# Two gated attention layers with projections and a final normalisation

A Trainium2 kernel in Tile, and a series of changes to it. Each change is traced through the code, then its result is given.

The kernel records every engine call in a `Plan` and keeps, for each tile, the accesses made to it; `record` derives data waits (`deps`) and pure ordering edges (`order`) from them. `order` then runs a list-scheduling model over the five engines, and `emit` issues the calls in the sequence that the model started them. Weights are loaded by SP into `raw` tiles and split by ACT and DVE into high and low float32r parts; TensorE forms projections, scores, transposes and products in PSUM banks of the tags `acc`, `s`, `t` and `pv`, and ACT and DVE evacuate them and, with GpSimd, finish them. A tile's first access waits for all accesses of the tile `bufs` places earlier in its ring and follows the first access of its predecessor, and every other access follows the tile's own first access.

## The inputs

The reference program's inputs, by name, type and shape:

~~~text
x: float32 [1, 256, 2048]
positions: int32 [1, 256]
norm_w: float32 [2, 2048]
final_norm_w: float32 [2048]
a_w_in: float32 [1, 2048, 4608]
a_sinks: float32 [1, 32]
a_w_out: float32 [1, 2048, 2048]
b_w_in: float32 [1, 2048, 5728]
b_cmp_k_pos: float32 [1, 32, 64]
b_cmp_k_w1: float32 [1, 2048, 256]
b_cmp_k_w2: float32 [1, 256, 64]
b_cmp_v_pos: float32 [1, 32, 64]
b_cmp_v_w1: float32 [1, 2048, 256]
b_cmp_v_w2: float32 [1, 256, 64]
b_w_out: float32 [1, 2048, 2048]
c_w_in: float32 [0, 2048, 8192]
c_conv_w: float32 [0, 3, 2048]
c_w_out: float32 [0, 2048, 2048]
~~~

## The kernel

This version passes the check below. Parts that the changes do not touch are left out, as marked.

~~~python
import heapq
import math
from collections import deque
from contextlib import ExitStack
import numpy as np
import concourse.bass as bass
import concourse.tile as tile
from concourse import mybir
from concourse._compat import with_exitstack
F32 = mybir.dt.float32
F32R = mybir.dt.float32r
I32 = mybir.dt.int32
AF = mybir.ActivationFunctionType
OP = mybir.AluOpType
AX = mybir.AxisListType
P = 128
D = 2048
KT = D // P
NT = 2
S = NT * P
NG = 4
HPG = 8
HD = 64
NB = 512
EPS = 1e-5
NEG = -3.0e38
FIRST, LAST = 1 << 20, -(1 << 20)
FLOOR = -1.0e38
NC_CMP = 15
CH = 256
KEYS_B = 2 * S + 16
INV_FREQ = [1.0, 0.1939227432012558, 0.03760603070259094, 0.007292664609849453,
            0.0014142135623842478, 0.00027424818836152554, 5.3182957344688475e-05,
            1.0313385246263351e-05]
MAGIC = 12582912.0
TWO_PI = (6.28125, 0.0019350051879882812, 3.019916050561733e-07)
def _sliced_shape(shape, idx):
    idx = idx if isinstance(idx, tuple) else (idx,)
    out, box, d = [], [], 0
    for i in idx:
        if i is None:
            out.append(1)
            continue
# ... lines 44 to 52 left out
def _rearranged_shape(shape, pattern, kw):
    def parse(side):
        groups, cur = [], None
        for tok in side.replace("(", " ( ").replace(")", " ) ").split():
            if tok == "(":
                cur = []
            elif tok == ")":
                groups.append(cur)
                cur = None
            elif cur is None:
                groups.append([tok])
            else:
# ... lines 65 to 68 left out
    for group, n in zip(lhs, shape):
        free = [a for a in group if a not in size]
        known = math.prod(size[a] for a in group if a in size)
        for a in free:
            size[a] = n // known
    return tuple(math.prod(size[a] for a in g) for g in rhs)
class View:
    def __init__(self, base, steps, shape, dtype, box):
        self.base, self.steps, self.shape, self.dtype, self.box = base, steps, tuple(shape), dtype, box
    def _with(self, step, shape=None, dtype=None, box=None):
        return View(self.base, self.steps + (step,), shape or self.shape, dtype or self.dtype, box or self.box)
    def __getitem__(self, idx):
        shape, box = _sliced_shape(self.shape, idx)
        return self._with(lambda a: a[idx], shape, box=None if self.steps else box)
    def rearrange(self, pattern, **kw):
        return self._with(lambda a: a.rearrange(pattern, **kw), _rearranged_shape(self.shape, pattern, kw))
    def bitcast(self, dt):
        return self._with(lambda a: a.bitcast(dt), dtype=dt)
    def to_broadcast(self, shape):
        return self._with(lambda a: a.to_broadcast(shape), shape)
    def strides(self, ap):
        return self._with(lambda a: bass.AP(tensor=a.tensor, offset=a.offset, ap=[a.ap[0]] + ap),
                          (self.shape[0],) + tuple(n for _, n in ap))
    def resolve(self):
        a = self.base.real()
        for step in self.steps:
            a = step(a)
        return a
class Tile(View):
    def __init__(self, plan, pool, shape, dtype, tag, name, bufs, psum):
        super().__init__(self, (), shape, dtype, None)
        self.pool, self.tag, self.name, self.bufs, self.psum = pool, tag, name, bufs, psum
        self.accesses, self.tile, self.left, self.made = [], None, 0, False
        ring = plan.rings.setdefault((id(pool), tag), [])
        self.before = ring[-1] if ring else None
        self.old = ring[-bufs] if len(ring) >= bufs else None
        ring.append(self)
    def real(self):
        if not self.made:
            if self.before is not None:
                self.before.real()
            self.made = True
            self.tile = self.pool.tile(list(self.shape), self.dtype, tag=self.tag, name=self.name, bufs=self.bufs)
        return self.tile
class Ring:
    def __init__(self, plan, pool, psum=False):
        self.plan, self.pool, self.psum = plan, pool, psum
    def tile(self, shape, dtype, name, tag=None, bufs=1):
        return Tile(self.plan, self.pool, shape, dtype, tag or name, name, bufs, self.psum)
class Engine:
    def __init__(self, plan, name, real):
        self.plan, self.name, self.real = plan, name, real
    def __getattr__(self, method):
        return lambda *args, **kw: self.plan.record(self, method, args, kw)
class Op:
    pass
def _overlap(a, b):
    return a is None or b is None or all(x[0] < y[1] and y[0] < x[1] for x, y in zip(a, b))
def _price(eng, method, args, kw, out, ins):
    n = math.prod(out.shape[1:]) if out is not None else 0
    if eng == "PE":
        lhs = args[1] if len(args) > 1 else kw["lhsT"]
        r = lhs.dtype == F32R
        if method == "transpose":
            return (out.shape[-1] * (1 if r else 2) / 2.4 + 2, 0)
        if r:
            return (max(n, 256) / 2.4 + 2, 0)
        return (n * (4 if out.shape[0] > 64 else 2) / 2.4 + 2, 0)
    if method == "dma_start":
        return (1050 if eng == "POOL" else 60, 2200)
    ptrs = sum(isinstance(kw.get(k), View) for k in ("scale", "bias", "scalar", "scalar1"))
    ptrs += sum(isinstance(a, View) and math.prod(a.shape[1:]) == 1 and n > 2 for a in args[1:])
    psum = any(v.base.psum for v in ins)
    if eng == "ACT":
        return (0.833 * n + (51 if psum else 93) + 93 * ptrs + (93 if "accum_out" in kw else 0), 0)
    if eng == "DVE":
        fast = method in ("tensor_copy", "tensor_scalar") and not psum
        m = max(n, *(math.prod(v.shape[1:]) for v in ins)) if ins else n / 2
        return ((0.52 if fast else 1.042) * m + 69 + 61 * ptrs + 10, 0)
    return (1.667 * n + 185 + (300 if kw.get("op") == OP.pow else 0), 0)
class Plan:
    LATENCY = {"PE": 220, "ACT": 150, "DVE": 150, "POOL": 150, "SP": 0}
    SLACK = {"PE": 0, "ACT": 0, "DVE": 0, "POOL": 0, "SP": 0}
    BYTES_NS = 350.0
    def __init__(self):
        self.rings, self.ops, self.early = {}, [], 0
    def record(self, eng, method, args, kw):
        operands = list(enumerate(args)) + list(kw.items())
        outs = [a for n, a in operands if isinstance(a, View) and n in (0, "out", "accum_out")]
        ins = [a for n, a in operands if isinstance(a, View) and n not in (0, "out", "accum_out")]
        op = Op()
        op.i, op.eng, op.early = len(self.ops), eng.name, self.early
        op.deps, op.order = set(), set()
        def emit():
            def real(a):
                return a.resolve() if isinstance(a, View) else a
            return getattr(eng.real, method)(*[real(a) for a in args], **{k: real(a) for k, a in kw.items()})
        op.emit = emit
        for vs, writes in ((ins, False), (outs, True)):
            for v in vs:
                b = v.base
                if not b.accesses:
                    if b.before is not None and b.before.accesses:
                        op.order.add(b.before.accesses[0][0])
                else:
                    op.order.add(b.accesses[0][0])
                for j, box, wrote, who in b.accesses:
                    if ((writes or wrote) and _overlap(v.box, box)) or (b.psum and who != eng.name):
                        op.deps.add(j)
        for vs, writes in ((ins, False), (outs, True)):
            for v in vs:
                v.base.accesses.append((op.i, v.box, writes, eng.name))
        op.bases = {id(v.base): v.base for v in ins + outs}.values()
        for b in op.bases:
            b.left += 1
        op.deps.discard(op.i)
        op.order.discard(op.i)
        big = [v for v in outs if v is not kw.get("accum_out")]
        op.cost, op.tail = _price(eng.name, method, args, kw, big[0] if big else None, ins)
        op.bytes = 0
        if method == "dma_start":
            v = (outs + ins)[0]
            op.bytes = 4 * math.prod(v.shape)
        self.ops.append(op)
        return op
    def order(self):
        ops = self.ops
        for ring in self.rings.values():
            for b in ring:
                if b.old is not None and b.accesses:
                    ops[b.accesses[0][0]].deps.update(a[0] for a in b.old.accesses)
        users = [[] for _ in ops]
        left = [0] * len(ops)
        ready = [0.0] * len(ops)
        for op in ops:
            left[op.i] = len(op.deps) + len(op.order)
            for d in op.deps:
                users[d].append((op.i, True))
            for d in op.order:
                users[d].append((op.i, False))
        free = dict.fromkeys(self.LATENCY, 0.0)
        waiting = {e: [] for e in free}
        able = {e: [] for e in free}
        events, dma_free = [0.0], 0.0
        for op in ops:
            if not left[op.i]:
                heapq.heappush(waiting[op.eng], (0.0, op.i))
        started = []
        while events:
            t = heapq.heappop(events)
            moved = True
            while moved:
                moved = False
                for e in free:
                    if free[e] > t:
                        continue
                    while waiting[e] and waiting[e][0][0] <= t:
                        i = heapq.heappop(waiting[e])[1]
                        heapq.heappush(able[e], (i - ops[i].early, i))
                    if not able[e]:
                        if waiting[e]:
                            heapq.heappush(events, waiting[e][0][0])
                        continue
                    i = heapq.heappop(able[e])[1]
                    op = ops[i]
                    op.start = t
                    end = t + op.cost
# ... lines 236 to 240 left out
                    started.append((t, i))
                    moved = True
                    for u, data in users[i]:
                        o = ops[u]
                        at = t
                        if data:
                            at = end + (0 if o.eng == op.eng and not op.bytes
                                        else self.LATENCY[op.eng] + self.SLACK[o.eng])
                        ready[u] = max(ready[u], at)
                        left[u] -= 1
                        if not left[u]:
                            heapq.heappush(waiting[o.eng], (ready[u], u))
                            heapq.heappush(events, max(t, ready[u]))
        assert len(started) == len(ops)
        self.length = max(op.start + op.cost for op in ops)
        return [ops[i] for _, i in started]
    def emit(self):
        for op in self.order():
            op.emit()
            for b in op.bases:
                b.left -= 1
                if not b.left:
                    b.tile = None
@with_exitstack
def trunk(ctx: ExitStack, tc: tile.TileContext, x, positions, norm_w, final_norm_w,
          a_w_in, a_sinks, a_w_out, b_w_in, kc_pos, kc_w1, kc_w2, vc_pos, vc_w1, vc_w2,
          b_w_out, consts, out):
    nc = tc.nc
    plan = Plan()
    PE, ACT, DVE, POOL, SP = (Engine(plan, n, e) for n, e in (
        ("PE", nc.tensor), ("ACT", nc.scalar), ("DVE", nc.vector), ("POOL", nc.gpsimd), ("SP", nc.sync)))
    sb = Ring(plan, ctx.enter_context(tc.tile_pool(name="sb", bufs=1)))
    pp = Ring(plan, ctx.enter_context(tc.tile_pool(name="pp", bufs=1, space=bass.MemoryType.PSUM)), psum=True)
    ctx.enter_context(tc.manual_schedule())
    def acc_bank(name):
        return pp.tile([P, NB], F32, tag="acc", name=name, bufs=3)
    def s_bank(name):
        return pp.tile([P, NB], F32, tag="s", name=name, bufs=2)
    def t_bank(name, dt=F32):
        return pp.tile([P, 4, P], dt, tag="t", name=name, bufs=2)
    def dram(ap, off, pattern):
        return bass.AP(tensor=ap.tensor, offset=ap.offset + off, ap=pattern)
    def copy(out, in_, scale=1.0):
        ACT.activation(out, in_, AF.Copy, scale=scale)
    pos_i = sb.tile([P, NT], I32, name="pos_i")
    POOL.dma_start(pos_i, dram(positions, 0, [[1, P], [P, NT]]))
    cst = sb.tile([P, P + 8], F32, name="cst")
    SP.dma_start(cst, dram(consts, 0, [[CW, P], [1, P + 8]]))
    ident = cst[:, 0:P]
    xt = [sb.tile([P, D], F32, name=f"x{t}") for t in range(NT)]
    for h in range(2):
        for t in range(NT):
            SP.dma_start(xt[t][:, h * 1024:(h + 1) * 1024],
                         dram(x, t * P * D + h * 1024, [[D, P], [1, 1024]]))
        if h == 0:
            nw = sb.tile([32, 512], F32, tag="q32", name="nw", bufs=2)[:, 0:P]
            SP.dma_start(nw, dram(norm_w, 0, [[P, 32], [1, P]]))
    sinks = sb.tile([P, 32], F32, name="sinks")
    POOL.dma_start(sinks, dram(a_sinks, 0, [[0, P], [1, 32]]))
    identr = sb.tile([P, P], F32R, name="identr")
    DVE.tensor_copy(identr, ident)
    nhalf = sb.tile([P, 1], F32, name="nhalf")
    DVE.memset(nhalf, -0.5)
    posf = sb.tile([P, NT], F32, name="posf")
    DVE.tensor_copy(posf, pos_i)
    ang = sb.tile([P, NT, 8], F32, name="ang")
    for t in range(NT):
        DVE.tensor_scalar(ang[:, t], cst[:, P:P + 8], posf[:, t:t + 1], None, op0=OP.mult)
    red = sb.tile([P, 2, NT, 8], F32, name="red")
    rnd = sb.tile([P, 2, NT, 8], F32, name="rnd")
# ... lines 311 to 322 left out
    cs = sb.tile([P, NT, 2, 8], F32, name="cs")
    sn = sb.tile([P, NT, 2, 8], F32, name="sn")
# ... lines 325 to 328 left out
    mask = sb.tile([P, 4, P], F32, name="mask")
    mask_c = sb.tile([P, NT, 16], F32, name="mask_c")
    for m in (mask, mask_c):
        POOL.memset(m, 0.0)
    for m in (mask[:, 0], mask[:, 2]):
        POOL.affine_select(out=m, in_=m, pattern=[[-1, P]], compare_op=OP.is_ge, fill=NEG,
                           base=0, channel_multiplier=1)
    POOL.affine_select(out=mask[:, 3], in_=mask[:, 3], pattern=[[1, P]], compare_op=OP.is_ge,
                       fill=NEG, base=-1, channel_multiplier=-1)
    for t in range(NT):
        POOL.affine_select(out=mask_c[:, t], in_=mask_c[:, t], pattern=[[-16, 16]],
                           compare_op=OP.is_ge, fill=NEG, base=P * t - 31, channel_multiplier=1)
    mflat = mask.rearrange("p a b -> p (a b)")
    nsink = sb.tile([P, 32], F32, name="nsink")
    DVE.tensor_scalar(nsink, sinks, -1.0, None, op0=OP.mult)
    gT = sb.tile([P, 32], F32, name="gT")
    tb = t_bank("nwT")
    PE.transpose(tb[:, 0, 0:32], nw, ident[0:32, 0:32])
    copy(gT, tb[:, 0, 0:32])
    urgent, queue = deque(), deque()
# ... lines 349 to 364 left out
    def background():
        state["credit"] = min(state["credit"] + state["rate"], 2 * state["rate"] + 200)
        while state["credit"] > 0:
            c = run_one()
            if c is None:
                state["credit"] = min(state["credit"], 0.0)
                return
            state["credit"] -= c
    def need(flag):
        while flag not in flags:
            c = run_one()
            assert c is not None, flag
    def new_hT():
        return (sb.tile([P, KT, S], F32R, tag="hT_hi", name="hT_hi"),
                sb.tile([P, KT, S], F32R, tag="hT_lo", name="hT_lo"))
    ssq = [sb.tile([P, NT, 4], F32, name=f"ssq{i}") for i in range(3)]
    rms = [sb.tile([P, NT], F32, name=f"r{i}") for i in range(3)]
    rq = [sb.tile([P, NT], F32, name=f"rq{i}") for i in range(2)]
    rh = [sb.tile([P, NT], F32, name=f"rh{i}") for i in range(2)]
    rbc = sb.tile([P, S], F32, name="rbc")
    def square(i, t, j):
        junk = sb.tile([P, NB], F32, tag="q32", name="junk", bufs=2)
        ACT.activation(junk, xt[t][:, j * NB:(j + 1) * NB], AF.Square, accum_out=ssq[i][:, t, j:j + 1])
    def rstd(i):
        ms = sb.tile([P, NT], F32, tag="ms", name="ms", bufs=2)
        DVE.tensor_reduce(ms, ssq[i], AX.X, OP.add)
        DVE.tensor_scalar(ms, ms, 1.0 / D, EPS, op0=OP.mult, op1=OP.add)
        POOL.tensor_tensor(out=rms[i], in0=ms, in1=nhalf.to_broadcast([P, NT]), op=OP.pow)
    def scales(i):
        rstd(i)
        DVE.tensor_scalar(rq[i], rms[i], HD ** -0.5, None, op0=OP.mult)
        DVE.tensor_scalar(rh[i], rms[i], 0.5, None, op0=OP.mult)
    def scale_rows(i):
        tb = t_bank("rbc")
        for t in range(NT):
            PE.transpose(tb[:, t, :], rh[i][:, t:t + 1].to_broadcast([P, P]), ident)
        copy(rbc, tb[:, 0:2, :].rearrange("p a b -> p (a b)"))
    def hT_col(i, hT, t, j):
        tb = t_bank("xT")
        for k in range(4):
            kt = 4 * j + k
            PE.transpose(tb[:, k, :], xt[t][:, kt * P:(kt + 1) * P], ident)
        for k in range(4):
            kt = 4 * j + k
            g = gT[:, i * KT + kt:i * KT + kt + 1]
            hi = hT[0][:, kt, t * P:(t + 1) * P]
            copy(hi, tb[:, k, :], scale=g)
            DVE.scalar_tensor_tensor(hT[1][:, kt, t * P:(t + 1) * P], tb[:, k, :], g, hi.bitcast(F32),
                                     op0=OP.mult, op1=OP.subtract)
# ... lines 414 to 416 left out
    def load(st):
        raw = sb.tile([P, 1024], F32, tag="raw", name="raw", bufs=4)
        st.raw = raw
        st.dma(raw)
    def split(st):
        n = st.cols
        plan.early = FIRST
        st.hi = sb.tile([P, 1024], F32R, tag="w_hi", name="w_hi", bufs=3)
        st.lo = sb.tile([P, 1024], F32R, tag="w_lo", name="w_lo", bufs=3)
        copy(st.hi[:, 0:n], st.raw[:, 0:n])
        DVE.tensor_sub(st.lo[:, 0:n], st.raw[:, 0:n], st.hi[:, 0:n])
        plan.early = 0
    def w_dma(w, row0, nk, col0, ncol, width):
        def dma(raw):
            SP.dma_start(raw[:, 0:nk * ncol].rearrange("p (k n) -> p k n", k=nk),
                         dram(w, row0 * width + col0, [[width, P], [P * width, nk], [1, ncol]]))
        return dma
    def add_steps(w, width, col0, kind, act, post, before=None):
        blk = {}
        def mk(i):
# ... lines 437 to 439 left out
            def half(b):
# ... lines 441 to 446 left out
                for kk in range(2):
                    kt = 2 * i + kk
                    wh, wl = (w_[:, kk * NB:(kk + 1) * NB] for w_ in (st.hi, st.lo))
                    for pi, (ai, w_) in enumerate(((0, wh), (0, wl), (1, wh))):
                        first = kt == 0 and pi == 0
                        last = kt == KT - 1 and pi == 2
                        if kind == "tok":
                            plan.early = LAST
                            PE.matmul(ps, hT[ai][:, kt, b * P:(b + 1) * P], w_, start=first, stop=last)
                            plan.early = 0
                        else:
                            plan.early = LAST
                            for f in range(2):
                                fc = (2 * b + f) * P
                                PE.matmul(ps[:, f * S:(f + 1) * S], w_[:, fc:fc + P], hT[ai][:, kt, :],
                                          start=first and f == 0, stop=last, skip_group_check=True)
                            plan.early = 0
                if i == KT // 2 - 1:
# ... lines 465 to 469 left out
    def rope(v, t, nh):
        tmp = sb.tile([P, 2, HPG, 16], F32, tag="rope", name="rope")
        a, b = tmp[:, 0, 0:nh, :], tmp[:, 1, 0:nh, :]
        def bc(tab, lo, n):
            return tab[:, t].rearrange("p a b -> p (a b)")[:, None, lo:lo + n].to_broadcast([P, nh, n])
        POOL.tensor_tensor(out=a, in0=v[:, :, 0:16], in1=bc(cs, 0, 16), op=OP.mult)
        POOL.tensor_tensor(out=b[:, :, 0:8], in0=v[:, :, 8:16], in1=bc(sn, 0, 8), op=OP.mult)
        POOL.tensor_tensor(out=b[:, :, 8:16], in0=v[:, :, 0:8], in1=bc(sn, 8, 8), op=OP.mult)
        POOL.tensor_tensor(out=v[:, :, 0:16], in0=a, in1=b, op=OP.add)
    qs = {}
    def post_q(layer, g):
        def post(t, ps):
            q32 = sb.tile([P, HPG, HD], F32, tag="q32", name="q32", bufs=2)
            copy(q32.rearrange("p h d -> p (h d)"), ps, scale=rq[layer][:, t:t + 1])
            rope(q32, t, HPG)
            s = sb.tile([P, HPG, 2, HD], F32R, tag="qs", name="qs", bufs=2)
            copy(s[:, :, 0, :], q32)
            DVE.tensor_sub(s[:, :, 1, :], q32, s[:, :, 0, :])
            qs[layer, g, t] = s
            flags.add(("q", layer, g, t))
        return post
    def q_transposed(layer, g, t):
        s = qs.pop((layer, g, t))
        qT = sb.tile([P, HPG, P], F32R, tag="qT", name="qT", bufs=2)
        for h in range(2):
            tb = t_bank("qT", F32R)
            for i in range(4):
                PE.transpose(tb[:, i, :], s[:, 4 * h + i].rearrange("p a d -> p (a d)"), identr)
            copy(qT[:, 4 * h:4 * h + 4, :], tb.bitcast(F32))
            yield 230.0
        return qT
    def key_stack(k32, n, name):
        s = sb.tile([P, 2, NG, 2, HD], F32R, tag="qs", name=name, bufs=2)
        src = k32[0:n, :, None, :].to_broadcast([n, NG, 2, HD])
        copy(s[0:n, 0], src)
        DVE.tensor_sub(s[0:n, 1], src, s[0:n, 0])
        return s
    def keys_to(kT, s, off):
        for hl in range(2):
            tb = t_bank("kT", F32R)
            for g in range(NG):
                PE.transpose(tb[:, g, :], s[:, hl, g].rearrange("p a d -> p (a d)"), identr)
            copy(kT[:, :, hl, off:off + P], tb.bitcast(F32))
            yield 230.0
    def post_kv(layer, kT, offs, vt):
        def post(t, ps):
            k32 = sb.tile([P, HPG, HD], F32, tag="q32", name="k32", bufs=2)[:, 0:NG]
            copy(k32.rearrange("p h d -> p (h d)"), ps[:, 0:256], scale=rms[layer][:, t:t + 1])
            DVE.tensor_scalar(vt()[:, t, :], ps[:, 256:512], rms[layer][:, t:t + 1], None, op0=OP.mult)
            rope(k32, t, NG)
            s = key_stack(k32, P, "kstack")
            urgent.append(keys_to(kT(), s, offs[t]))
        return post
    us = {}
    def post_z(layer, g):
        def post(b, ps):
            if b == 0:
                us[layer, g] = sb.tile([P, 4, S], F32, tag="u", name="u", bufs=2)
            u = us[layer, g][:, 2 * b:2 * b + 2, :]
            DVE.tensor_tensor(u, ps.rearrange("p (a b) -> p a b", a=2),
                              rbc[:, None, :].to_broadcast([P, 2, S]), op=OP.mult)
            th = sb.tile([P, 2, S], F32, tag="q32", name="th", bufs=2)
            ACT.activation(th, u, AF.Tanh)
            DVE.scalar_tensor_tensor(u, th, 1.0, u, op0=OP.add, op1=OP.mult)
            if b == 1:
                flags.add(("z", layer, g))
        return post
    def new_aT():
        return (sb.tile([P, KT, S], F32R, tag="aT_hi", name="aT_hi"),
                sb.tile([P, KT, S], F32R, tag="aT_lo", name="aT_lo"))
    def finalize(layer, g, t, pv, aT):
        while ("z", layer, g) not in flags:
            yield None
        u = us[layer, g][:, :, t * P:(t + 1) * P]
        DVE.tensor_tensor(u, u, pv, op=OP.mult)
        hi = aT[0][:, 4 * g:4 * g + 4, t * P:(t + 1) * P]
        copy(hi, u)
        DVE.tensor_sub(aT[1][:, 4 * g:4 * g + 4, t * P:(t + 1) * P], u, hi)
        flags.add(("a", layer, g, t))
        yield 0.0
    def evac(i, out, in_):
        if i % 2:
            DVE.tensor_copy(out, in_)
        else:
            copy(out, in_)
    def pt_tile():
        return sb.tile([P, 4, P], F32, tag="pt", name="pt", bufs=4)
    def pv_pair(pv, v, pts, first, last):
        for par in range(2):
            PE.matmul(pv[par * HD:(par + 1) * HD], v, pts[par], start=first, stop=last)
    def a_scores(g, t, kT, qT, par, sm, nm, den):
        n = (t + 1) * P
# ... lines 562 to 564 left out
        for i0 in range(0, 4, per):
            ps = s_bank("s")
            for i in range(i0, i0 + per):
                o = ps[:, (i - i0) * n:(i - i0 + 1) * n]
                for hl in range(2):
                    PE.matmul(o, qT[:, 2 * i + par, :], kT[:, g, hl, k0:k0 + n], start=hl == 0, stop=hl == 1)
            for i in range(i0, i0 + per):
                h = g * HPG + 2 * i + par
# ... lines 573 to 578 left out
        es = sb.tile([P, 4], F32, tag="es", name="es", bufs=2)
# ... lines 580 to 583 left out
        DVE.reciprocal(den, den)
        POOL.tensor_tensor(out=sm[0][:, :, 0:n], in0=sm[0][:, :, 0:n],
                           in1=den[:, :, None].to_broadcast([P, 4, n]), op=OP.mult)
        yield 0.0
    def p_transposed(sms, br, off, k):
        pts = []
        for par in range(2):
            tb = t_bank("pT")
            for i in range(4):
                PE.transpose(tb[:, i, :], sms[par][br][:, i, off:off + P], ident)
            pt = pt_tile()
            evac(par + k, pt, tb)
            pts.append(pt)
            yield 440.0
        return pts
    def sm_tile():
        return sb.tile([P, 4, S], F32, tag="sm", name="sm", bufs=4)
    def pv_blocks(sms, blocks, pv, close):
        prev = None
        for k, (br, off, v) in enumerate(blocks):
            pts = yield from p_transposed(sms, br, off, k)
            if prev:
                pv_pair(pv, *prev, prev_first, False)
                yield 900.0
            prev, prev_first = (v, pts), k == 0
        pv_pair(pv, *prev, prev_first, close)
        yield 900.0
    def zip_pieces(a, b):
        live = [x_ for x_ in (a, b) if x_ is not None]
        while live:
            for x_ in list(live):
                try:
                    yield next(x_)
                except StopIteration:
                    live.remove(x_)
    def pv_bank():
        return pp.tile([P, 4, P], F32, tag="pv", name="pv", bufs=1)
    def a_front(g, t, kT, box):
        while ("q", 0, g, t) not in flags:
            yield None
        qT = yield from q_transposed(0, g, t)
        sms = []
        for par in range(2):
            sm = [sm_tile()]
            nm = sb.tile([P, 4], F32, tag="nm", name="nm", bufs=4)
            den = sb.tile([P, 4], F32, tag="den", name="den", bufs=4)
            yield from a_scores(g, t, kT, qT, par, sm, nm, den)
            sms.append(sm)
        box.append(sms)
    def a_back(g, t, vt, sms, aT):
        pv = pv_bank()
        gs = slice(g * HD, (g + 1) * HD)
        yield from pv_blocks(sms, [(0, i * P, vt[:, t - i, gs]) for i in range(t + 1)], pv, True)
        yield from finalize(0, g, t, pv, aT)
    def pipeline(units, front, back):
        prev = None
        for u in units + [None]:
            box = []
            fr = front(*u, box) if u else None
            bk = back(*prev[0], prev[1]) if prev else None
            yield from zip_pieces(fr, bk)
            prev = (u, box[0]) if u else None
    A_IN = a_w_in.shape[2]
    hT0 = new_hT()
    kTA = sb.tile([P, NG, 2, KEYS_B], F32R, tag="kT", name="kTA")
    vA = sb.tile([P, NT, NG * HD], F32, tag="va", name="vA")
    aTA = new_aT()
    def first_block(i):
        if i not in first_done:
            first_done.add(i)
            j = i // 2 + 1
            if j < 4:
                hT_col(0, hT0, i % 2, j)
            for t, jj in {0: [(0, 0), (0, 1)], 1: [(1, 0), (1, 1)], 2: [(0, 2), (0, 3)], 3: [(1, 2), (1, 3)]}.get(i, []):
                square(0, t, jj)
            if i == 4:
                scales(0)
            if i == 5:
                scale_rows(0)
# ... lines 663 to 670 left out
    def out_before(layer):
        def before(i):
            for t in range(NT):
                need(("a", layer, i // 2, t))
        return before
    def hT_gen(j):
        for t in range(NT):
            hT_col(1, hT1[0], t, j)
            yield 440.0
        flags.add(("hT", j))
        if j == 3:
            scales(1)
            yield 0.0
            scale_rows(1)
            yield 220.0
    def post_out_a(j):
        def post(t, ps):
            cols = slice(j * NB, (j + 1) * NB)
            DVE.tensor_tensor(xt[t][:, cols], ps, xt[t][:, cols], op=OP.add)
            square(1, t, j)
            if t == NT - 1:
                if not hT1:
                    hT1.append(new_hT())
                urgent.append(hT_gen(j))
        return post
# ... lines 696 to 699 left out
    B_IN = b_w_in.shape[2]
    hT_b = lambda: hT1[0]
    lay = {}
    def b_tiles():
        lay["kT"] = sb.tile([P, NG, 2, KEYS_B], F32R, tag="kT", name="kTB")
        lay["vs"] = sb.tile([P, NT, NG * HD], F32, tag="va", name="vs")
        lay["vw"] = sb.tile([P, NT, NG * HD], F32, tag="vw", name="vw")
        lay["kc"] = [room(NG * P).rearrange("p (g u) -> p g u", g=NG) for _ in range(2)]
        lay["vbd"] = sb.tile([P, NG, P], F32R, tag="vbd", name="vbd")
        lay["gate"] = sb.tile([P, NT, 3, 32], F32, tag="gate", name="gate")
        DVE.memset(lay["kT"][:, :, :, 271:272].bitcast(F32), 0.0)
        DVE.memset(lay["vbd"].bitcast(F32), 0.0)
    def kc_gen(t, s):
        for kind in range(2):
            tb = t_bank("kcT")
            for g in range(NG):
                PE.transpose(tb[:, g, :], s[:, kind * NG + g].rearrange("p a d -> p (a d)"), ident)
            for par in range(2):
                rows = slice(par * HD, (par + 1) * HD)
                evac(par, lay["kc"][kind][rows, :, t * HD:(t + 1) * HD], tb[rows, :, par::2])
            yield 440.0
        if t == NT - 1:
            for kind in range(2):
                yield from mlp_inputs(kind)
    def post_kc(t, ps):
        if t == 0:
            b_tiles()
        s = sb.tile([P, 2 * NG, 2, HD], F32, tag="qs", name="kcdup", bufs=2)
        DVE.tensor_scalar(s, ps.rearrange("p (a d) -> p a d", d=HD)[:, :, None, :].to_broadcast([P, 2 * NG, 2, HD]),
                          rms[1][:, t:t + 1], None, op0=OP.mult)
        urgent.append(kc_gen(t, s))
    mlp = {}
    POS = {0: kc_pos, 1: vc_pos}
    W1 = {0: kc_w1, 1: vc_w1}
    W2 = {0: kc_w2, 1: vc_w2}
    def room(n, rows=P):
        o = mlp["used"]
        mlp["used"] += n
        return mlp["room"][0:rows, o:o + n]
    def mlp_loads():
        mlp["X"] = sb.tile([P, KT * S], F32R, tag="aT_hi", name="X")
        mlp["room"] = sb.tile([P, KT * S], F32, tag="aT_lo", name="room")
        mlp["used"] = 0
        for kind in range(2):
            mlp["pos", kind] = room(P, KT)
            POOL.dma_start(mlp["pos", kind], dram(POS[kind], 0, [[P, KT], [1, P]]))
            mlp["w2", kind] = room(2 * HD).rearrange("p (a d) -> p a d", a=2)
            POOL.dma_start(mlp["w2", kind], dram(W2[kind], 0, [[HD, P], [P * HD, 2], [1, HD]]))
        mlp["fold"] = room(60, 122)
        POOL.dma_start(mlp["fold"], dram(consts, P + 8, [[CW, 122], [1, 60]]))
        mlp["sel"] = room(NG * HD, 60).rearrange("p (a d) -> p a d", a=NG)
        POOL.dma_start(mlp["sel"], dram(consts, P + 68, [[CW, 60], [HD, NG], [1, HD]]))
    def mlp_inputs(kind):
        tb = t_bank("posT")
        PE.transpose(tb[:, 0, 0:KT], mlp["pos", kind], ident[0:KT, 0:KT])
        X = mlp["X"][:, kind * 2048:kind * 2048 + KT * 122].rearrange("p (k m) -> p k m", k=KT)
        posT = tb[:, 0, 0:KT]
# ... lines 757 to 769 left out
    def mlp_tail(kind, ps):
        H = room(CH)
# ... lines 772 to 774 left out
        for ut in range(2):
            PE.matmul(tb[:, ut, 0:60], H[0:122, ut * P:(ut + 1) * P], mlp["fold"], start=True, stop=True)
        xg, x3 = (room(120).rearrange("p (a b) -> p a b", a=2) for _ in range(2))
        copy(xg, tb[:, 0:2, 0:60])
# ... lines 779 to 787 left out
        for ut in range(2):
            PE.matmul(tb[0:60, 0, 0:HD], xg[:, ut, :], mlp["w2", kind][:, ut, :], start=ut == 0, stop=ut == 1)
        c32 = room(HD, 60)
        copy(c32, tb[0:60, 0, 0:HD])
        yield 220.0
        if kind == 0:
            s = sb.tile([P, 1024], F32R, tag="qs", name="cstack", bufs=2)[0:60, 0:256].rearrange(
# ... lines 795 to 800 left out
            for hl in range(2):
                PE.transpose(tb[:, hl, 0:60], s[:, hl].rearrange("p a d -> p (a d)"), identr[0:60, 0:60])
            for hl in range(2):
                copy(lay["kT"][:, :, hl, 256:271],
# ... lines 805 to 807 left out
        else:
            yield 0.0
            tb = t_bank("vsel")
            for g in range(NG):
                for b in range(2):
                    PE.matmul(tb[b * HD:(b + 1) * HD, g, 0:HD], mlp["sel"][:, g, :], c32, start=True, stop=True)
            vh = sb.tile([P, 1024], F32R, tag="qs", name="vh", bufs=2)[:, 0:256].rearrange("p (g d) -> p g d", g=NG)
            copy(vh, tb[:, :, 0:HD])
# ... lines 816 to 825 left out
    def add_mlp(kind):
        box = {}
        def mk(i):
# ... lines 829 to 831 left out
            def half(b):
                if i == 0 and b == 0:
                    need(("X", kind))
                    box["ps"] = acc_bank("mlp")
                X = mlp["X", kind]
                ps = box["ps"]
                for kk in (2 * b, 2 * b + 1):
                    kt = 4 * i + kk
                    for pi, w_ in enumerate((st.hi, st.lo)):
                        PE.matmul(ps[0:122, 0:CH], X[:, kt, :], w_[:, kk * CH:(kk + 1) * CH],
                                  start=kt == 0 and pi == 0, stop=kt == KT - 1 and pi == 1)
                if i == 3 and b == 1:
                    urgent.append(mlp_tail(kind, ps))
            st.halves = [lambda: half(0), lambda: half(1)]
# ... lines 846 to 848 left out
    def gate_gen(g32):
        tb = t_bank("gate")
        for t in range(NT):
            PE.transpose(tb[:, t, 0:96], g32[:, t * P:(t + 1) * P], ident[0:96, 0:96])
        for t in range(NT):
            o = lay["gate"][:, t].rearrange("p a b -> p (a b)")
            ACT.activation(o, tb[:, t, 0:96], AF.Tanh, scale=rh[1][:, t:t + 1])
        DVE.tensor_scalar(lay["gate"], lay["gate"], 0.5, 0.5, op0=OP.mult, op1=OP.add)
        flags.add("gate")
        yield 220.0
    def add_gates():
        box = {}
        def mk(i):
# ... lines 862 to 864 left out
            def half(b):
                if i == 0 and b == 0:
                    box["ps"] = acc_bank("gates")
                ps, hT = box["ps"], hT_b()
                for kk in range(4 * b, 4 * b + 4):
                    kt = 8 * i + kk
                    wh, wl = (w_[:, kk * 96:(kk + 1) * 96] for w_ in (st.hi, st.lo))
                    for pi, (ai, w_) in enumerate(((0, wh), (0, wl), (1, wh))):
                        PE.matmul(ps[0:96, 0:S], w_, hT[ai][:, kt, :], start=kt == 0 and pi == 0,
                                  stop=kt == KT - 1 and pi == 2)
                if i == 1 and b == 1:
                    g32 = room(S, 96)
                    copy(g32, ps[0:96, 0:S])
# ... lines 878 to 882 left out
    def b_before(i):
        if i % 2 == 0:
            need(("hT", i // 2))
    def b_add(col, kind, post, before=None):
        add_steps(b_w_in[0], B_IN, col, kind, hT_b, post, before=before)
# ... lines 888 to 898 left out
    def b_scores(g, t, qT, par, sm, nm, den, sc):
        kT = lay["kT"]
        for i in range(4):
# ... lines 902 to 907 left out
            for off, n in spans:
                ps = s_bank("s")
                banks.append(ps)
                for hl in range(2):
                    PE.matmul(ps[:, 0:n], qT[:, h, :], kT[:, g, hl, off:off + n], start=hl == 0, stop=hl == 1)
            if t == 0:
                parts = [(banks[0][:, 0:P], mflat[:, 0:P]), (banks[0][:, 144:272], mflat[:, 0:P])]
# ... lines 915 to 936 left out
    def cmp_softmax(g, t, sc):
        mx = sb.tile([P, HPG], F32, tag="mx", name="mx")
# ... lines 939 to 947 left out
        pc = sb.tile([P, HPG, 2, 2, 16], F32R, tag="pc", name="pc")
# ... lines 949 to 952 left out
    def b_front(g, t, box):
# ... lines 954 to 957 left out
        sc = sb.tile([P, HPG, 16], F32, tag="sc", name="sc", bufs=2)
        for par in range(2):
            sm = [sm_tile() for _ in range(2)]
            nm = sb.tile([P, 2, 4], F32, tag="nmb", name="nmb", bufs=4)
            den = sb.tile([P, 2, 4], F32, tag="denb", name="denb", bufs=4)
# ... lines 963 to 967 left out
    def b_back(g, t, ctx_):
# ... lines 969 to 984 left out
        pcT = sb.tile([P, 4, P], F32R, tag="pt", name="pcT", bufs=4)
# ... lines 986 to 993 left out
    def post_out_b(j):
        def post(t, ps):
            cols = slice(j * NB, (j + 1) * NB)
            if not gf:
                gf["t"] = sb.tile([P, KT * S], F32, tag="hT_hi", name="gf")[:, 0:D]
                POOL.dma_start(gf["t"], dram(final_norm_w, 0, [[0, P], [1, D]]))
            DVE.tensor_tensor(xt[t][:, cols], ps, xt[t][:, cols], op=OP.add)
            square(2, t, j)
            POOL.tensor_tensor(out=xt[t][:, cols], in0=xt[t][:, cols], in1=gf["t"][:, cols], op=OP.mult)
        return post
# ... lines 1004 to 1010 left out
    AHEAD, LOADS = 2, 4
# ... lines 1012 to 1045 left out
CW = P + 8 + 60 + NG * HD
# ... lines 1047 to 1061 left out
_INS = ["x", "positions", "norm_w", "final_norm_w", "a_w_in", "a_sinks", "a_w_out", "b_w_in",
        "b_cmp_k_pos", "b_cmp_k_w1", "b_cmp_k_w2", "b_cmp_v_pos", "b_cmp_v_w1", "b_cmp_v_w2", "b_w_out"]
def kernel(**inputs):
# ... lines 1065 to 1070 left out
    for name, a in data.items():
        arrays[f"in_{name}"] = a
        args.append(nc.dram_tensor(f"in_{name}", a.shape, mybir.dt.from_np(a.dtype), kind="ExternalInput").ap())
    args.append(nc.dram_tensor("out_0", (1, S, D), F32, kind="ExternalOutput").ap())
# ... lines 1075 to 1079 left out
~~~

## The check

Each version is built for the chip and then run in the instruction-level simulator with its race detector on. The run must end, and the outputs must be finite and agree with the reference within bounds. A version can fail by a data race (a PSUM bank conflict among them), a semaphore race, a deadlock, NaN or inf, wrong values, a read of memory that it has not written, or a refusal by the build. The simulator fills memory that was never written with NaN and refuses most reads of bytes that still belong to an earlier tile. Tile gives a tile its slot at its first write; tiles of one tag take their slots in the order in which the code first writes them, while other ready work may be reordered; a deadlock over slots is found when the kernel is built.

## Change 1, to the kernel above

~~~diff
--- before.py
+++ after.py
@@ -98,16 +98,15 @@
     def __init__(self, plan, pool, shape, dtype, tag, name, bufs, psum):
         super().__init__(self, (), shape, dtype, None)
         self.pool, self.tag, self.name, self.bufs, self.psum = pool, tag, name, bufs, psum
-        self.accesses, self.tile, self.left, self.made = [], None, 0, False
+        self.accesses, self.tile = [], None
         ring = plan.rings.setdefault((id(pool), tag), [])
         self.before = ring[-1] if ring else None
         self.old = ring[-bufs] if len(ring) >= bufs else None
         ring.append(self)
     def real(self):
-        if not self.made:
+        if self.tile is None:
             if self.before is not None:
                 self.before.real()
-            self.made = True
             self.tile = self.pool.tile(list(self.shape), self.dtype, tag=self.tag, name=self.name, bufs=self.bufs)
         return self.tile
 class Ring:
@@ -168,19 +167,16 @@
             for v in vs:
                 b = v.base
                 if not b.accesses:
+                    if b.old is not None:
+                        op.deps.update(a[0] for a in b.old.accesses)
                     if b.before is not None and b.before.accesses:
                         op.order.add(b.before.accesses[0][0])
-                else:
-                    op.order.add(b.accesses[0][0])
                 for j, box, wrote, who in b.accesses:
                     if ((writes or wrote) and _overlap(v.box, box)) or (b.psum and who != eng.name):
                         op.deps.add(j)
         for vs, writes in ((ins, False), (outs, True)):
             for v in vs:
                 v.base.accesses.append((op.i, v.box, writes, eng.name))
-        op.bases = {id(v.base): v.base for v in ins + outs}.values()
-        for b in op.bases:
-            b.left += 1
         op.deps.discard(op.i)
         op.order.discard(op.i)
         big = [v for v in outs if v is not kw.get("accum_out")]
@@ -193,10 +189,6 @@
         return op
     def order(self):
         ops = self.ops
-        for ring in self.rings.values():
-            for b in ring:
-                if b.old is not None and b.accesses:
-                    ops[b.accesses[0][0]].deps.update(a[0] for a in b.old.accesses)
         users = [[] for _ in ops]
         left = [0] * len(ops)
         ready = [0.0] * len(ops)
@@ -257,10 +249,6 @@
     def emit(self):
         for op in self.order():
             op.emit()
-            for b in op.bases:
-                b.left -= 1
-                if not b.left:
-                    b.tile = None
 @with_exitstack
 def trunk(ctx: ExitStack, tc: tile.TileContext, x, positions, norm_w, final_norm_w,
           a_w_in, a_sinks, a_w_out, b_w_in, kc_pos, kc_w1, kc_w2, vc_pos, vc_w1, vc_w2,
~~~

The change has `record` collect the waits on `b.old` from the accesses recorded so far, and removes the order edge to a tile's first access, the `made` flag and the dropping of tile handles. Two things are to be checked: whether every read of an `sm` tile by `b_back` is recorded before `b_front` first accesses its successor, and whether the `f == 1` matmul in `add_steps` follows the bank's `start` matmul.

`pipeline` zips `b_front` of one unit with `b_back` of the unit before. `b_front` takes four `sm` tiles a unit and `bufs=4`, so each `b.old` belongs to that earlier unit; reads of it recorded in a later piece miss the set, and their order is unguarded. In `add_steps` f == 0 and f == 1 write disjoint 256-column boxes on PE, so only the removed edge tied f == 1 to the start. Both faults lie beyond the first `t` tiles.

`hT_col` writes `tb[:, k, :]`, four disjoint boxes, and only k = 0 carries waits on other `t` tiles. Column blocks 0 and 1 of `xt[0]` arrive in one DMA, so k = 1 to 3 of both `xt[0]` tiles are emitted and fill both slots. The `xt[1]` tile between them then needs a third.

The first tile's k = 0 follows `nwT`, whose `nw` SP loads behind the first halves of both `xt` tiles, and every `copy(hi, ...)` needs `gT` from it. No slot is freed: deadlock.

Verdict: it deadlocks.

Result: the version deadlocked.

~~~text
DeadlockException: Deadlock detected!
Tile xT_142 (needed by I-154, InstMatmult from kernel.py::164) is waiting for a slot of tag 't' of pool 'pp' (bufs=2); all of that tag's slots are held by xT_130, xT_143.
Tile raw_224 (needed by I-225, InstDMACopy from kernel.py::164) is waiting for a slot of tag 'raw' (without tag= or offset=, a tile's tag is its name) of pool 'sb' (bufs=4); all of that tag's slots are held by raw_79, raw_81, raw_83, raw_85.
If the tiles on a line above must be live at the same time, raise bufs= for their tag or give some of them another tag.
  line 1063, in kernel: with tile.TileContext(nc) as tc:
~~~

## Change 2, to the kernel above

~~~diff
--- before.py
+++ after.py
@@ -148,7 +148,7 @@
     return (1.667 * n + 185 + (300 if kw.get("op") == OP.pow else 0), 0)
 class Plan:
     LATENCY = {"PE": 220, "ACT": 150, "DVE": 150, "POOL": 150, "SP": 0}
-    SLACK = {"PE": 0, "ACT": 0, "DVE": 0, "POOL": 0, "SP": 0}
+    SLACK = {"PE": 400, "ACT": 0, "DVE": 0, "POOL": 0, "SP": 0}
     BYTES_NS = 350.0
     def __init__(self):
         self.rings, self.ops, self.early = {}, [], 0
~~~

The change raises the `PE` entry of `SLACK` from 0 to 400, so `order` counts cross-engine results as ready for TensorE 400 ns later in its model. Two things are to be checked: whether every op is still emitted after all members of its `deps` and `order` sets, and whether the `hl` matmul pairs that share one `s_bank` in `a_scores` are still emitted without interleaving.

`SLACK` is read only in `self.LATENCY[op.eng] + self.SLACK[o.eng]`, after `record` has finished. `left[op.i] = len(op.deps) + len(op.order)` counts each member, `users` holds one entry for each, and `left[u] -= 1` runs once that member is in `started`. The 400 moves a ready time, never a count. Every member is emitted first, so all accesses to `b.old` precede a tile's first access, its other accesses follow, and no circle over slots can form.

A start matmul clears the written bits of its whole 2 KiB bank on the 32-partition quadrants it writes (the Trainium skill, "PSUM — Partial Sum Buffer"), here all of them, so no other head's start may split a pair. Both `hl` matmuls write the same `o`: hl = 1 depends on hl = 0 on one engine, where `at` is `end` without slack. `qT` is common to both, and the `kT` halves pass through tag `t` ahead of it; all are ACT copies, set back by the same 150 + 400. At `end`, `(i - ops[i].early, i)` ranks hl = 1 before the next head's higher-indexed hl = 0. The pairs stay whole.

Verdict: it passes the check.

Result: the version passed the check.

## Change 3, on top of change 2

~~~diff
--- before.py
+++ after.py
@@ -168,10 +168,10 @@
             for v in vs:
                 b = v.base
                 if not b.accesses:
+                    if b.old is not None:
+                        op.deps.update(a[0] for a in b.old.accesses)
                     if b.before is not None and b.before.accesses:
                         op.order.add(b.before.accesses[0][0])
-                else:
-                    op.order.add(b.accesses[0][0])
                 for j, box, wrote, who in b.accesses:
                     if ((writes or wrote) and _overlap(v.box, box)) or (b.psum and who != eng.name):
                         op.deps.add(j)
@@ -257,10 +257,6 @@
     def emit(self):
         for op in self.order():
             op.emit()
-            for b in op.bases:
-                b.left -= 1
-                if not b.left:
-                    b.tile = None
 @with_exitstack
 def trunk(ctx: ExitStack, tc: tile.TileContext, x, positions, norm_w, final_norm_w,
           a_w_in, a_sinks, a_w_out, b_w_in, kc_pos, kc_w1, kc_w2, vc_pos, vc_w1, vc_w2,
~~~

The change also adds waits on `b.old` at record time, keeps those added in `order`, and removes the order edge to a tile's first access and the release of handles in `emit`. Two things are to be checked: whether the `f == 1` matmul in `add_steps` is emitted after the `f == 0` matmul that starts the bank, and whether slots are freed while `b.tile` keeps its handle.

In `add_steps` f == 0 writes columns 0 to 255 of the bank with `start=first and f == 0`, and f == 1 writes 256 to 511. The boxes are disjoint and both run on PE, so the removed `op.order.add(b.accesses[0][0])` was the one line between them. A start emitted second clears the bits under f == 1 and would lose a term: a fault that needs a kernel that builds. `b.tile = None` drops a Python handle; a slot's release follows the tile's accessors, so keeping the handle holds nothing.

The same lost edge acts earlier, in `hT_col`. Its four transposes write disjoint `tb[:, k, :]`, and the waits on `b.old` and `b.before` sit on k = 0 alone. When `xt[0][:, 0:1024]` lands, k = 1 to 3 of its two `xT` tiles go out and take both slots of tag `t`.

Next on PE is the `xt[1]` tile, which finds none. Freeing either slot needs k = 0, ordered after `nwT`, and copies scaled by `gT`, made from `nwT`. The `nw` DMA follows the first halves of both `xt` tiles on SP, so those transposes queue behind the waiting one. The build deadlocks.

Verdict: it deadlocks.

Result: the version deadlocked.

~~~text
DeadlockException: Deadlock detected!
Tile xT_146 (needed by I-154, InstMatmult from kernel.py::165) is waiting for a slot of tag 't' of pool 'pp' (bufs=2); all of that tag's slots are held by xT_138, xT_147.
Tile raw_222 (needed by I-223, InstDMACopy from kernel.py::165) is waiting for a slot of tag 'raw' (without tag= or offset=, a tile's tag is its name) of pool 'sb' (bufs=4); all of that tag's slots are held by raw_79, raw_81, raw_83, raw_85.
If the tiles on a line above must be live at the same time, raise bufs= for their tag or give some of them another tag.
  line 1071, in kernel: with tile.TileContext(nc) as tc:
~~~
